# A change to a kernel

A Trainium2 kernel in raw Bass. Each change is traced through the code before it is run; then its result is given, and at the end why.

## The inputs

From the reference program:

~~~python
D_MODEL = 1024
BATCH = 1
SEQ = 256
DEPTH = 1
GRID_W = 64
CTX_LEN = 256
HEAD_DIM = 64
ROPE_THETA = 10000.0
NORM_EPS = 1e-6
Q_BLOCK = 128
DIFF_HEADS = 4
DIFF_V_DIM = 2 * HEAD_DIM
DIFF_WIDTH = DIFF_HEADS * DIFF_V_DIM
GQA_Q_HEADS = 8
GQA_KV_HEADS = 2
GQA_GROUP = GQA_Q_HEADS // GQA_KV_HEADS
GQA_WIDTH = GQA_Q_HEADS * HEAD_DIM
MIX_WIDTH = DIFF_WIDTH + GQA_WIDTH
GQA_KV_WIDTH = GQA_KV_HEADS * HEAD_DIM
IN_COLS = 3 * DIFF_WIDTH + GQA_WIDTH + 2 * GQA_KV_WIDTH
_IN_SPLITS = (DIFF_WIDTH, 2 * DIFF_WIDTH, 3 * DIFF_WIDTH,
              3 * DIFF_WIDTH + GQA_WIDTH, 3 * DIFF_WIDTH + GQA_WIDTH + GQA_KV_WIDTH)
PEER_HEADS = 8
PEER_N_KEYS = 128
PEER_N_EXPERTS = PEER_N_KEYS * PEER_N_KEYS
PEER_QUERY_DIM = 256
PEER_HALF = PEER_QUERY_DIM // 2
PEER_TOPK = 16
PEER_CHUNK = 128
DEPTH_2 = 2
MIX_WIDTH_2 = D_MODEL
FOURIER_WIDTH = MIX_WIDTH_2 // 2
N_HEADS = (MIX_WIDTH_2 - FOURIER_WIDTH) // HEAD_DIM
N_KV_HEADS = 2
KV_GROUP = N_HEADS // N_KV_HEADS
BLOCK = 128
def setup_inputs(seed=0):
    out = dict(first_inputs(seed))
    for name, value in second_inputs(seed + 1).items():
        if name != "x":
            out[name + "_2"] = value
    return out
def setup_inputs(seed=0):
    import zlib
    import numpy as np
    out = dict(_drawn_inputs(seed))
    spreads = {}
    factors = {'norm1_g': 8.0,
     'norm2_g': 8.0,
     'diff_lq1': 8.0,
     'diff_lq2': 3.224,
     'diff_subln_g': 7.713,
     'gqa_q_norm_g': 8.0,
     'gqa_k_norm_g': 8.0,
     'peer_wq': 3.511,
     'peer_subkeys': 3.488,
     'peer_u': 3.946,
     'peer_v': 3.521,
     'norm1_2': 3.694,
     'b_fourier_2': 3.774,
     'q_norm_2': 8.0,
     'k_norm_2': 8.0,
     'sink_2': 8.0,
     'g_fourier_out_2': 6.167,
     'g_attn_out_2': 5.327,
     'norm2_2': 5.524,
     'conv_b_2': 5.462}
    for name, (base, spread) in spreads.items():
        noise = np.random.default_rng([zlib.crc32(name.encode()), seed]).standard_normal(out[name].shape)
        drawn = base * np.exp(spread * noise) if base else spread * noise
        out[name] = __import__('jax').numpy.asarray(drawn.astype(out[name].dtype))
    for name, factor in factors.items():
        out[name] = (out[name] * factor).astype(out[name].dtype)
    return out
~~~

## The kernel

This version passes the check below. Parts that the changes do not touch are left out, as marked.

~~~python
from contextlib import ExitStack
import numpy as np
import concourse.bass as bass
from concourse import mybir
F32 = mybir.dt.float32
F32R = mybir.dt.float32r
U32 = mybir.dt.uint32
ALU = mybir.AluOpType
ACT = mybir.ActivationFunctionType
AX = mybir.AxisListType
P = 128
D = 1024
S = 256
# ... lines 14 to 33 left out
MOD_A = 4
MODA_ORDER = (0, 2, 1, 3)
MOD_B = 6
MOD_C = 2
IN1 = 5
OUT1 = 2
OUT_AT = MOD_A + IN1 + MOD_B
B1_SLOTS = OUT_AT + OUT1 + MOD_C
MODS = MOD_A + MOD_B + MOD_C
IN_PIECES = (4, 2, 4, 4, 4)
IN_SLOT = (4, 5, 7, 9, 11)
MODB_SLOT = (6, 8, 10, 12, 13, 14)
IP = sum(IN_PIECES)
def in_end(b):
    return sum(IN_PIECES[:b + 1])
UP = FF // 256
DOWN = (FT + 3) // 4
LSLOTS = 3 + 1 + 1 + 2 + UP + DOWN
assert LSLOTS % RING == 0
SLOT_WIDTH = {1: 2048, 3: 2048 + P, 4: 2048, LSLOTS - 1: 2048}
PIECE = 1024
PIECES = 3
SPLIT = [(0, 4), (1, 2), (2, 4), (5, 4), (6, 4)] + [(7 + j, 4) for j in range(UP)] \
    + [(7 + UP + j, min(4, FT - 4 * j)) for j in range(DOWN)]
WO_AT = [(5 + n, 2 * half + q) for half in range(2) for n in range(2) for q in range(2)]
PIECE_AT = [(j, q) for j, n in SPLIT if j < 5 for q in range(n)] + WO_AT \
    + [(j, q) for j, n in SPLIT if j > 6 for q in range(n)]
PL = len(PIECE_AT)
def slot_end(j):
    return max(p for p, (i, q) in enumerate(PIECE_AT) if i <= j) + 1
P_O, P_UP, P_DOWN = slot_end(2), slot_end(6), slot_end(6 + UP)
assert slot_end(5) == P_O + 6
assert PL % PIECES == 0
S_NORM1, S_NORM2 = 0, 8
TILES_AT = {(0, S_NORM2): 0, (1, S_NORM1): 8, (1, S_NORM2): 16}
MIX_TILES = ((0, 0, 5), (0, 1, 3), (1, 0, 5), (1, 1, 5))
MIX_BANK = ((2, 0), (6, 4))
SCORE_BANK = (0, 2, 0, 2, 0, 2, 0, 0)
NS = 16
GROUP = 4
SLOTS = (11, 12, 3, 0, 1, 2, 4, 5, 13, 14, 15, 6, 7)
KEPT = 4
GROUPS = TOPK // GROUP
STAGES = NC * PH
def place(n, k):
    return SLOTS[(TOPK * n + k) % len(SLOTS)]
def turn_of(n, k):
    return (TOPK * n + k) // len(SLOTS) + 1
LAST_USE = {at: g + 1 for g in range(TOPK * STAGES) for at in (SLOTS[g % len(SLOTS)],)}
ENDS = tuple(GROUP * (g + 1) for g in range(GROUPS))
LAST_ENDS = (4, 8, 10, 12, 13, 14, 15, 16)
CONST = dict(ident=128, c2=16, bmod=48, n1g=8, n2g=8, subg=1, sum4=2, lam=256, gqn=64, gkn=64,
             cos1=128, sin1=128, cos2=128, sin2=128, iota=16, mask=512, dfts=2 * DFT, fg=1024, fgc=8, fsym=3)
LPAR = dict(n1=8, n2=8, qn=64, kn=64, sink=8, gmix=8, bf=512, conv=FT * 8)
def offsets(widths):
    out, at = {}, 0
    for name, w in widths.items():
        out[name] = (at, w)
        at += w
    return out, at
CO, CW = offsets(CONST)
LO, LW = offsets(LPAR)
T_QK, T_BASE = 0, 10
L_AT, L_QK = 0, 4
L_TILES = 8
TB = 4
# ... lines 100 to 105 stand in the diff
MODB_PARTS = (2, 2, 2, 2, 2, 2, 2, 2, 3, 3, 3, 2, 0, 0, 0, 0)
UNIT_HEADS = ((0, 4, 1, 5, 2, 6, 3, 7), (4, 5, 6, 7, 0, 1, 2, 3))
OUT_ORDER = (4, 5, 6, 7, 0, 1, 2, 3)
QPAIRS = ((0, 1), (2, 3), (4, 5), (6,), (7,))
class Chain:
    def __init__(self, eng, sem, passed):
        self.eng, self.sem, self.passed, self.base, self.n = eng, sem, passed, 0, 0
    def run(self, ins, settle=False):
        ins.then_inc(self.sem, 1)
        self.n += 1
        self.eng.wait_ge(self.sem, self.base + self.n)
        if settle:
            self.eng.sem_inc(self.passed, 1)
    def enter(self, var, per):
        self.start, self.per = self.base + self.n, per
        self.base, self.n = self.start + var * per, 0
    def leave(self, trips):
        assert self.n == self.per, f"{self.n} steps, {self.per} declared"
        self.base, self.n = self.start + trips * self.per, 0
def program(nc, x, ctx, const, lpar, b1w, wq, sk, uv, lw, out):
    with ExitStack() as stack:
        def sb(name, shape, dt=F32):
            return stack.enter_context(nc.sbuf_tensor(name, shape, dt))
        def sem(name):
            return stack.enter_context(nc.semaphore(name))
        ring = sb("ring", [P, RING, SLOT])
        with nc.sbuf_tensor("arena", [P, 82 * 256], F32) as arena, nc.sbuf_tensor("hT", [P, KD, S], F32) as hT, \
                nc.sbuf_tensor("skb", [P, 2 * PH * NKEY], F32) as skb, nc.sbuf_tensor("wqb", [P, KD, 256], F32) as wqb:
            pass
        arena_r = sb("arena_r", [P, 82 * 256], F32R)
        hH = sb("hH", [P, KD, S], F32R)
        skb_r = sb("skb_r", [P, 2 * PH * NKEY], F32R)
        wqb_r = sb("wqb_r", [P, KD * 256], F32R)
        sil4 = sb("sil4", [P, KD, 4], F32R)
        xr = sb("xr", [P, NC, D])
        cst = sb("cst", [P, CW])
        lps = sb("lps", [P, LAYERS, LW])
        modrow = wqb[:, 0:4, :].rearrange("p a b -> p (a b)").rearrange("p (a b) -> p a b", a=2)
        sm = sb("sm", [P, 512])
        ids = sb("ids", [P, 2, TOPK], U32)
        pos = sb("pos", [P, 2, TOPK], U32)
        sidx = sb("sidx", [P, 2, TOPK], U32)
        wk = sb("wk", [P, 2 * P])
        fg2 = sb("fg2", [P, D])
        wq_kept = sb("wq_kept", [P, KD, 256])
        rot = sb("rot", [P, 4, NC * HD])
        ps = stack.enter_context(nc.psum_tensor("ps", [P, 8, 512], F32))
        def area(kb, *shape, of=arena):
            n = int(np.prod(shape))
            a = of[:, kb * 256:kb * 256 + n]
            if len(shape) == 2:
                return a.rearrange("p (a b) -> p a b", a=shape[0])
            if len(shape) == 3:
                return a.rearrange("p (a b c) -> p a b c", a=shape[0], b=shape[1])
            return a
        def con(name):
            at, w = CO[name]
            return cst[:, at:at + w]
        def lpv(l, name):
            at, w = LO[name]
            return lps[:, l, at:at + w]
        ident = con("ident")
        small_at = [0]
        def small(*shape):
            n = int(np.prod(shape))
            a = sm[:, small_at[0]:small_at[0] + n]
# ... lines 172 to 196 left out
        PT = area(32, 2, 2, 512)
# ... lines 198 to 305 left out
        sc_done, mx_ready, exp_done, probs_ready = (sem(n) for n in ("sc_done", "mx_ready", "exp_done", "probs_ready"))
        pt_done, pt_act, pv_done, pv_out = (sem(n) for n in ("pt_done", "pt_act", "pv_done", "pv_out"))
        gd_ready, gb_done, gb_out = sem("gd_ready"), sem("gb_done"), sem("gb_out")
        o_tile, o_out, wo_used, wo_out = sem("o_tile"), sem("o_out"), sem("wo_used"), sem("wo_out")
# ... lines 310 to 473 left out
                        cols_, k = slice(kk * 512, (kk + 1) * 512), 2 * q + kk
                        last = nc.scalar.activation(high_of(l, p)[:, cols_], piece_raw(p)[:, cols_], ACT.Copy,
                                                    scale=lpv(l, "gmix")[:, k:k + 1])
                    last.then_inc(w_hi, 1)
                    continue
                nc.scalar.activation(high_of(l, p), piece_raw(p), ACT.Copy).then_inc(w_hi, 1)
        def weight_rest(dve, l, *pieces):
            for p in pieces:
                dve.wait_ge(w_hi, l * PL + p + 1)
                if P_O <= p < P_UP:
                    for kk in range(2):
                        cols_, k = slice(kk * 512, (kk + 1) * 512), 2 * PIECE_AT[p][1] + kk
                        last = nc.vector.scalar_tensor_tensor(low_of(l, p)[:, cols_], piece_raw(p)[:, cols_],
                                                              lpv(l, "gmix")[:, k:k + 1],
                                                              high_of(l, p)[:, cols_].bitcast(F32),
                                                              ALU.mult, ALU.subtract)
                    last.then_inc(w_lo, 1)
                    continue
                nc.vector.tensor_tensor(low_of(l, p), piece_raw(p), high_of(l, p).bitcast(F32), ALU.subtract)\
                    .then_inc(w_lo, 1)
        def stile(g0, k):
            return ps[:, (0, 1, 2, 3, 6, 7, 0, 1)[k] if g0 == S_NORM1 else k, 0:S]
        def tiles_high(act, l, g0, dst, gain, tiles=range(KD)):
            for k in tiles:
                act.wait_ge(stile_done, TILES_AT[l, g0] + k + 1)
                nc.scalar.activation(dst[:, k, :], stile(g0, k), ACT.Copy, scale=gain[:, k:k + 1]).then_inc(hi_out, 1)
        def tiles_rest(dve, l, g0, dst, high, gain, tiles=range(KD)):
            for k in tiles:
                dve.wait_ge(hi_out, TILES_AT[l, g0] + k + 1)
                nc.vector.scalar_tensor_tensor(dst[:, k, :], stile(g0, k), gain[:, k:k + 1],
                                               high[:, k, :].bitcast(F32), ALU.mult, ALU.subtract).then_inc(lo_out, 1)
        def block_tile(c, k):
            if c == 0:
                return ps[:, k // 4, (k % 4) * P:(k % 4 + 1) * P]
            return ps[:, (2, 3, 6, 7)[k // 2], (k % 2) * P:(k % 2 + 1) * P]
        def block_high(act, c, tiles):
            for k in tiles:
                act.wait_ge(l1_tile, 3 + k // 2 if c else 1 + k // 4)
                nc.scalar.activation(hH[:, k, c * P:(c + 1) * P], block_tile(c, k), ACT.Copy, scale=lpv(0, "n1")[:, k:k + 1])\
                    .then_inc(l1_hi, 1)
        def block_rest(dve, c, tiles):
            for k in tiles:
                dve.wait_ge(l1_hi, KD + k - k % 2 + 2 if c else k - k % 4 + 4)
                nc.vector.scalar_tensor_tensor(hL_first[:, k, c * P:(c + 1) * P], block_tile(c, k), lpv(0, "n1")[:, k:k + 1],
                                               hH[:, k, c * P:(c + 1) * P].bitcast(F32), ALU.mult, ALU.subtract)\
                    .then_inc(l1_lo, 1)
        def mix_part(dst, i):
            half, c, bank = MIX_TILES[i]
            return dst[:, 4 * half:4 * half + 4, c * P:(c + 1) * P], ps[:, bank, :].rearrange("p (k n) -> p k n", k=4)
        def mix_high(act, l, i):
            dst, src = mix_part(mixH, i)
            act.wait_ge(mix_tile, l * 4 + i + 1)
            nc.scalar.activation(dst, src, ACT.Copy).then_inc(mix_hi, 1)
        def mix_rest(dve, l, i):
            dst, src = mix_part(mixL, i)
            dve.wait_ge(mix_hi, l * 4 + i + 1)
            nc.vector.tensor_tensor(dst, src, mix_part(mixH, i)[0].bitcast(F32), ALU.subtract).then_inc(mix_lo, 1)
        def units():
            return [(c, t) for c in range(NC) for t in UNIT_HEADS[c]]
        def act_pt(act, m):
            act.wait_ge(pt_done, m + 1)
            if m >= 2:
                act.wait_ge(pv_done, m - 1)
            for s in range(1 if units()[m][1] < DIFF else 2):
                last = nc.scalar.activation(PT[:, m % 2, s, :], ps[:, 4 + s, :], ACT.Copy)
            last.then_inc(pt_act, 1)
# ... lines 540 to 546 stand in the diff
                for s in range(2):
                    last = nc.scalar.activation(orow[:, c, t * P + s * HD:t * P + (s + 1) * HD],
                                                src[:, s * HD:(s + 1) * HD], ACT.Copy, scale=rz4[:, m % 4, s:s + 1])
            last.then_inc(pv_out, 1)
        def heads_norm1(dve, V, run, variance, newton, rotate, cos1, sin1, rt, piece):
            dve.wait_ge(sq_done, 2)
            run(V.tensor_reduce(ss[:, 0:16], sqq.rearrange("p c (h d) -> p (c h) d", d=HD), AX.X, ALU.add))
            run(V.tensor_reduce(ss[:, 16:24], sqk.rearrange("p c (h d) -> p (c h) d", d=HD), AX.X, ALU.add))
            variance(24, HD)
            piece(12)
            newton(24, 2)
            for raw, r0, nh, gain in ((gqraw, 0, 16, "gqn"), (gkraw, 16, 8, "gkn")):
                r3 = raw.rearrange("p c (h d) -> p (c h) d", d=HD)
                run(V.tensor_tensor(r3, r3, rstd[:, r0:r0 + nh].unsqueeze(2).broadcast_to([P, nh, HD]), ALU.mult))
                if r0 == 0:
                    piece(13)
                run(V.tensor_tensor(r3, r3, con(gain).unsqueeze(1).broadcast_to([P, nh, HD]), ALU.mult))
                if r0 == 0:
                    piece(14)
            for c in range(NC):
                run(V.tensor_copy(krow[:, c, 512:640], gkraw[:, c, :]))
                run(rotate(krow[:, 2 + c, 512:640], gkraw[:, 2 + c, :], cos1[:, c, :], sin1[:, c, :], 2, 2, rt))
                piece(15 + 2 * c)
                run(rotate(qrow[:, c, 512:1024], gqraw[:, c, :], cos1[:, c, :], sin1[:, c, :], 8, 2, rt))
                if c == 0:
                    piece(16)
        assert L_TILES % 2 == 0 and T_BASE % 2 == 0
        @block.sync
        def _(sp):
            head = CO["lam"][0]
            sp.dma_start(cst[:, 0:head], const[:, 0:head]).then_inc(const_in, 16)
            def b1_used(n):
                if n < MOD_A:
                    sp.wait_ge(a_raw, n + 1)
                    sp.wait_ge(a_lo, 2 * (n + 1))
                elif n in IN_SLOT:
                    sp.wait_ge(in_lo, in_end(IN_SLOT.index(n)))
                else:
                    sp.wait_ge(mod_sum, KD * (MODB_SLOT.index(n) + 1))
            def l_used(l, j):
                if j == 3:
                    sp.wait_ge(yt_done, l * 2 + 2)
                elif j == 4:
                    sp.wait_ge(l_yf, l * 2 + 2)
                else:
                    sp.wait_ge(w_lo, l * PL + slot_end(j))
            def load_layer(l, j):
                n = B1_SLOTS + j
                w = SLOT_WIDTH.get(j, SLOT)
                sp.dma_start(ring[:, n % RING, 0:w], lw[l, j, :, 0:w]).then_inc(slot_in[n % RING], 16)
            for n in range(B1_SLOTS):
                if n >= RING:
                    b1_used(n - RING)
                w = 2048 if n == IN_SLOT[1] else SLOT
                at = SLOT // 2 if n < MOD_A else 0
                if at:
                    sp.dma_start(ring[:, n, 0:at], b1w[n, :, 0:at]).then_inc(half_in[n], 16)
                sp.dma_start(ring[:, n % RING, at:w], b1w[n, :, at:w]).then_inc(slot_in[n % RING], 16)
                if n == 1:
                    sp.dma_start(ctxr, ctx.rearrange("(c p) d -> p c d", p=P)).then_inc(ctx_in, 16)
                    sp.dma_start(xr[:, :, :], x.rearrange("(c p) d -> p c d", p=P)).then_inc(x_in, 16)
                if n == MOD_A + 1:
                    sp.dma_start(cst[:, head:CW], const[:, head:CW]).then_inc(const2_in, 16)
                    sp.dma_start(g1b, const[:, CW:CW + D]).then_inc(g1_in, 16)
            sp.dma_start(lps[:, :, :], lpar.rearrange("l p n -> p l n")).then_inc(lpar_in, 16)
            sp.wait_ge(modcol_done, MOD_A + MOD_B)
# ... lines 613 to 681 left out
        def _(pe):
# ... lines 683 to 755 left out
                mod_parts(i, 4 + i)
            mod_cols(0, 6)
            mod_cols(1, 7)
            mod_raw(2, 4)
            pe.wait_ge(rows_ready, 1)
            norm1_tiles(0, 1, 2)
            mod_parts(2, 4)
            mod_raw(3, 5)
            norm1_tiles(3)
            mod_cols(2, 3)
            mod_parts(3, 5)
            pe.wait_ge(mod_out, 2)
            pe.wait_ge(n1_lo, 2)
            projected(0, (2, 3), False)
            mod_cols(3, 3, 8)
            projected(0, (0, 1))
            norm1_tiles(4, 5)
            pe.wait_ge(n1_lo, 4)
            projected(1, IN_CHUNKS[0])
            norm1_tiles(6, 7)
            pe.wait_ge(mod_out, MOD_A)
            for p, (b, q) in enumerate(IN_AT):
                if p < 2:
                    continue
                if b == 0:
                    pe.wait_ge(n1_lo, 2 * q + 2)
                elif q == 0 and b == 2:
                    pe.wait_ge(proj_act, 2)
                elif q == 0 and b == 3:
                    pe.wait_ge(proj_dve, 2)
                elif q == 0 and b == 4:
                    pe.wait_ge(proj_act, 6)
                projected(p, IN_CHUNKS[b])
                if b == 4 and q == 1:
                    pe.wait_ge(proj_act, 8)
                    mod_total(0, 4)
            pe.wait_ge(qk_ready, 1)
            pe.wait_ge(mod_out, MOD_A + 1)
            transposes(pe, T_QK, [[krow[:, j, k * P:(k + 1) * P] for j in range(4)] for k in range(5)]
                       + [[qrow[:, j, k * P:(k + 1) * P] for k in pair for j in range(NC)] for pair in QPAIRS], base=TURN_BANK)
            pe.wait_ge(tile_act, T_BASE // 2)
            pe.wait_ge(tile_dve, T_BASE // 2)
            def scores(m):
                c, t = units()[m]
                kt = min(t, 4)
                if m >= 2:
                    pe.wait_ge(exp_done, 2 * (m - 2) + 2)
                for s in range(2):
                    last = nc.tensor.matmul(ps[:, 2 * (m % 2) + s, :], qT[s * HD:(s + 1) * HD, t, c * P:(c + 1) * P],
                                            kT[s * HD:(s + 1) * HD, kt, :], start=True, stop=True)
                last.then_inc(sc_done, 1)
            def turn(m):
                c, t = units()[m]
                pe.wait_ge(probs_ready, m + 1)
                if m >= 1:
                    pe.wait_ge(pt_act, m)
                for s in range(1 if t < DIFF else 2):
                    src = Pd[:, m % 2, :] if t < DIFF else E[:, m % 2, s, :]
                    for kc in range(4):
                        last = nc.tensor.transpose(ps[:, 4 + s, kc * P:(kc + 1) * P], src[:, kc * P:(kc + 1) * P], ident)
                last.then_inc(pt_done, 1)
            def values(m):
                c, t = units()[m]
                pe.wait_ge(pt_act, m + 1)
                if m >= 2:
                    pe.wait_ge(pv_out, m - 1)
# ... lines 822 to 828 stand in the diff
                        for kc in range(4):
                            last = nc.tensor.matmul(ps[:, 6, at + s * HD:at + (s + 1) * HD],
                                                    PT[:, m % 2, s, kc * P:(kc + 1) * P],
                                                    vrow[:, kc, 512 + s * HD:512 + (s + 1) * HD],
                                                    start=(kc == 0), stop=(kc == 3))
                last.then_inc(pv_done, 1)
            def turned(c, blocks, bank):
                for k in blocks:
                    last = nc.tensor.transpose(ps[:, bank, (k % 4) * P:(k % 4 + 1) * P], orow[:, c, k * P:(k + 1) * P], ident)
                last.then_inc(o_tile, 1)
            def out_sums(n, bank, *steps):
                wait_slot(pe, OUT_AT + n)
                for i in steps:
                    k = OUT_ORDER[i]
                    last = nc.tensor.matmul(ps[:, bank, :], oT[:, k, :], out_weight(n, k), start=(i == 0),
                                            stop=(i == KD - 1), skip_group_check=True)
                if KD - 1 in steps:
                    last.then_inc(wo_used, 1)
            pe.wait_ge(const2_in, 16)
            pe.wait_ge(sil4_ready, 2)
            pe.wait_ge(proj_act, 10)
            scores(0)
            pe.wait_ge(proj_act, 12)
            scores(1)
# ... lines 853 to 860 stand in the diff
                    pe.wait_ge(mod_out, MOD_A + i)
                    mod_total(i, MODB_BANK[i - 1])
                if m == 10:
                    pe.wait_ge(pv_out, 8)
                    pe.wait_ge(mod_out, MOD_A + 5)
                    turned(0, range(4, KD), 7)
                elif m == 11:
                    pe.wait_ge(rows_ready, 2)
                    pe.wait_ge(o_out, 1)
                    turned(0, range(4), 7)
                elif m == 12:
                    pe.wait_ge(o_out, 2)
                    out_sums(0, 7, 0, 1)
                elif m == 13:
                    out_sums(0, 7, 2, 3)
                    pe.wait_ge(mod_out, MOD_A + MOD_B)
                    out_sums(1, 5, 0, 1)
                elif m == 14:
                    out_sums(1, 5, 2, 3)
                    out_sums(0, 7, 4, 5)
# ... lines 881 to 891 stand in the diff
                        pe.wait_ge(half_ready, c + 1)
                    elif k == 4:
                        pe.wait_ge(rows_ready, 3 + 2 * c)
                    last = nc.tensor.transpose(ps[:, banks[k // 4], (k % 4) * P:(k % 4 + 1) * P],
                                               xn2[c][:, k * P:(k + 1) * P], ident)
                    if k % 4 == 3:
                        last.then_inc(n2_done, 1)
            def queries(c, bank):
                for s in range(2):
                    for i in range(KD):
                        k = i // 2 + 4 * (i % 2)
                        if s == 0:
                            pe.wait_ge(n2_dve if i % 2 else n2_act, 4 * c + i // 2 + 1)
                        last = nc.tensor.matmul(ps[:, bank, s * P:(s + 1) * P], wqb[:, k, s * P:(s + 1) * P],
                                                hT[:, k, c * P:(c + 1) * P], start=(i == 0), stop=(i == KD - 1))
                return last
            def first_query(s, bank, places):
                for i in places:
                    k = i // 2 + 4 * (i % 2)
                    if s == 0:
                        pe.wait_ge(n2_dve if i % 2 else n2_act, i // 2 + 1)
                    last = nc.tensor.matmul(ps[:, bank, 0:P], wqb[:, k, s * P:(s + 1) * P], hT[:, k, 0:P],
                                            start=(i == 0), stop=(i == KD - 1))
                return last
            def first_keys(s, bank):
                pe.wait_ge(first_q_out, s + 1)
                nc.tensor.matmul(ps[:, bank, 0:NKEY], qTs[:, s, 0:P], skT[:, s, :], start=True, stop=True)\
                    .then_inc(first_s, 1)
            def key_sums(c):
                for s in range(2):
                    at = (2 * c + s) * NKEY
                    last = nc.tensor.matmul(ps[:, 1, at:at + NKEY], qTs[:, s, c * P:(c + 1) * P], skT[:, s, :],
                                            start=True, stop=True)
                return last
            def back_to_rows(c, banks):
                for half, bank in enumerate(banks):
                    for k in range(4):
                        last = nc.tensor.transpose(ps[:, bank, k * P:(k + 1) * P],
                                                   hT[:, 4 * half + k, c * P:(c + 1) * P], ident)
                    last.then_inc(row_done, 1)
            def cleared(*banks):
                for b in banks:
                    nc.tensor.matmul(ps[:, b, :], zero, cst[:, 0:512], start=True, stop=False, skip_group_check=True)
            norm2_tiles(0, (0, 1))
            pe.wait_ge(wq_in, 16)
            pe.wait_ge(pv_out, 16)
            first_query(0, 6, range(KD)).then_inc(first_q, 1)
            pe.wait_ge(wo_out, 2)
            first_query(1, 7, range(3))
# ... lines 941 to 949 stand in the diff
            pe.wait_ge(row_out, 1)
            turned(1, range(4), 0)
            pe.wait_ge(topk_read, 1)
            cleared(4, 5)
            pe.wait_ge(o_out, 4)
            out_sums(0, 2, 4, 5, 6, 7)
            out_sums(1, 3, 4, 5, 6, 7)
            mod_rows(MOD_A + MOD_B, 6)
            norm2_tiles(1, (0, 2))
            pe.wait_ge(wo_out, 4)
            queries(1, 3).then_inc(q_done, 1)
            pe.wait_ge(q_out, 1)
            pe.wait_ge(topk_read, 1)
            key_sums(1).then_inc(s_done, 1)
            back_to_rows(1, (0, 2))
            pe.wait_ge(row_out, 2)
            mod_cols(MOD_A + MOD_B, 7)
            mod_rows(MOD_A + MOD_B + 1, 6)
            def all_queries(h):
                if h <= KEPT:
                    pe.wait_ge(kept_in[h - 1], 16)
                else:
                    pe.wait_ge(wq_in, 16 * (h - KEPT + 1))
                head = kept_wq[h - 1] if h <= KEPT else wqb
                for s in range(2):
                    for k in range(KD):
                        last = nc.tensor.matmul(ps[:, 0, s * S:(s + 1) * S], head[:, k, s * P:(s + 1) * P], hT[:, k, :],
                                                start=(k == 0), stop=(k == KD - 1))
                last.then_inc(q_done, 1)
            def all_key_sums(h):
                pe.wait_ge(q_out, h + 1)
                pe.wait_ge(topk_read, 2 * h)
                for c in range(NC):
                    for s in range(2):
                        at = (2 * c + s) * NKEY
                        key = skT[:, 2 * h + s, :] if isinstance(h, int) else \
                            skT[:, bass.ds(2 * h + s, 1), :].rearrange("p a n -> p (a n)")
                        last = nc.tensor.matmul(ps[:, 1, at:at + NKEY], qTs[:, s, c * P:(c + 1) * P], key,
                                                start=True, stop=True)
                last.then_inc(s_done, 1)
            def keys(h):
                all_queries(h)
                all_key_sums(h)
            def experts(n, c, close=False, places=range(TOPK)):
                for k in places:
                    pe.wait_ge(diag_ready, TOPK * n + k + 1)
                    for b in range(2):
                        last = nc.tensor.matmul(ps[:, 4 + 2 * c + b, :], diag[:, k % 4, :],
                                                vrows[place(n, k)][:, b * 512:(b + 1) * 512], start=False,
                                                stop=(close and k == TOPK - 1), skip_group_check=True)
                    last.then_inc(pair_free, 1)
            experts(0, 0, places=range(GROUP))
            pe.wait_ge(row_out, 4)
            all_queries(1)
            mod_cols(MOD_A + MOD_B + 1, 3)
            experts(0, 0, places=range(GROUP, 2 * GROUP))
            all_key_sums(1)
            experts(0, 0, places=range(2 * GROUP, TOPK))
            pe.wait_ge(mod_out, MOD_A + MOD_B + 1)
            cleared(6, 7)
            experts(1, 1)
            keys(2)
            for i in range(1, PH - 2):
                experts(i * 2, 0)
                experts(i * 2 + 1, 1)
                keys(i + 2)
# ... lines 1016 to 1034 left out
            for l in range(LAYERS):
# ... lines 1036 to 1161 left out
                def lvalues(m):
# ... lines 1163 to 1165 left out
                    for g in range(2):
                        for kc in range(NC):
                            last = nc.tensor.matmul(ps[:, 4, g * HD:(g + 1) * HD],
                                                    PT2[:, m % 2, (2 * g + kc) * P:(2 * g + kc + 1) * P],
                                                    vrow2[:, kc, g * HD:(g + 1) * HD], start=(kc == 0), stop=(kc == 1))
                    last.then_inc(l_pv, 1)
                def turned(m):
# ... lines 1173 to 1175 left out
                    for g in range(2):
                        for kc in range(NC):
                            at = (2 * g + kc) * P
# ... lines 1179 to 1268 left out
        def _(act):
# ... lines 1270 to 1279 left out
            def roots(n, call):
                act.wait_ge(var_ready, call)
                nc.scalar.activation(root[:, 0:n], inv[:, 0:n], ACT.Sqrt).then_inc(root_done, 1)
# ... lines 1283 to 1300 left out
            roots(4, 1)
# ... lines 1302 to 1321 left out
            rows_high(4)
            in_high(act, 2)
            rows_high(5)
            in_high(act, 3)
            rows_high(6)
            rows_high(7)
            in_high(act, 4, 5, 6)
            def rows_out(b, j):
                src = ps[:, IN_BANK[b] + j, :]
                if b == 0:
                    nc.scalar.activation(krow[:, j, 0:512], src, ACT.Copy).then_inc(proj_act, 1)
                elif b == 1:
                    nc.scalar.activation(gkraw[:, j, :], src[:, 0:128], ACT.Copy)
                    nc.scalar.activation(vrow[:, j, 512:640], src[:, 128:256], ACT.Copy).then_inc(proj_act, 1)
                elif b == 2:
                    nc.scalar.activation(gqraw[:, j - 2, :], src, ACT.Copy).then_inc(proj_act, 1)
                else:
                    nc.scalar.activation(vrow[:, j, 0:512], src, ACT.Copy).then_inc(proj_act, 1)
            for j in range(2):
                rows_out(0, j)
            in_high(act, 7, 8)
            act.wait_ge(in_used, in_end(1))
            for j in range(4):
                rows_out(1, j)
            in_high(act, 9, 10, 11)
            act.wait_ge(in_used, in_end(2))
            for j in (2, 3):
                rows_out(2, j)
            act.wait_ge(proj_act, 8)
            nc.scalar.activation(sqk, gkraw, ACT.Square)
            nc.scalar.activation(sqq, gqraw, ACT.Square).then_inc(sq_done, 1)
            in_high(act, 12)
            roots(24, 2)
            in_high(act, 13, 14, 15, 16, 17)
            act.wait_ge(lam_sum, 1)
            nc.scalar.activation(lam[:, 0:2], lam[:, 2:4], ACT.Exp).then_inc(lam_exp, 1)
            act.wait_ge(in_used, IP)
            for j in range(4):
                rows_out(4, j)
            leave(act, ops_qk(), T_QK, 0, base=TURN_BANK)
            act.wait_ge(tile_done, T_BASE)
            def heads_in(call, blocks, bank, gain=1.0):
                act.wait_ge(o_tile, call)
                nc.scalar.activation(oT[:, blocks[0]:blocks[-1] + 1, :], ps[:, bank, :].rearrange("p (k n) -> p k n", n=P),
                                     ACT.Copy, scale=gain).then_inc(o_out, 1)
            for m, (c, t) in enumerate(units()):
                act.wait_ge(mx_ready, m + 1)
                if m >= 2:
                    act.wait_ge(pt_done, m - 1)
                for s in range(2):
                    nc.scalar.activation(E[:, m % 2, s, :], ps[:, 2 * (m % 2) + s, :], ACT.Exp,
                                         bias=nmx[:, m % 2, s:s + 1], scale=HD ** -0.5,
                                         accum_out=zs[:, m % 2, s:s + 1]).then_inc(exp_done, 1)
                if m >= 2:
                    act_rows(act, m - 2)
                if m >= 1:
                    act_pt(act, m - 1)
                if m == 8:
                    act.wait_ge(pv_out, 7)
                    nc.scalar.activation(head_sq[0], orow[:, 0, 0:512].rearrange("p (h d) -> p h d", d=P), ACT.Square)\
                        .then_inc(sq_done, 1)
                elif m == 10:
                    roots(4, 3)
                elif m == 11:
                    heads_in(1, range(4, KD), 7)
# ... lines 1387 to 1395 stand in the diff
                .then_inc(sq_done, 1)
            def norm2_in(c):
                act.wait_ge(n2_done, 2 * c + 1)
                for k in range(4):
                    nc.scalar.activation(hT[:, k, c * P:(c + 1) * P], ps[:, 0, k * P:(k + 1) * P], ACT.Identity,
                                         bias=modc[:, 24 + k, 0:1], scale=sc2[:, k:k + 1]).then_inc(n2_act, 1)
            def rows_in(c, banks):
                for half, bank in enumerate(banks):
                    act.wait_ge(row_done, 2 * c + half + 1)
                    nc.scalar.activation(hrow[:, c, half * 512:(half + 1) * 512], ps[:, bank, :], ACT.Copy)\
                        .then_inc(row_out, 1)
            def queries_in(c, bank, done, out_done):
                act.wait_ge(done, 1)
                nc.scalar.activation(qTs[:, :, c * P:(c + 1) * P],
                                     ps[:, bank, 0:S].rearrange("p (s n) -> p s n", s=2), ACT.Copy).then_inc(out_done, 1)
            def softmax(n, c):
# ... lines 1412 to 1418 stand in the diff
                act.wait_ge(first_q, s + 1)
                nc.scalar.activation(qTs[:, s, 0:P], ps[:, bank, 0:P], ACT.Copy).then_inc(first_q_out, 1)
            rows_in(0, (0, 7))
            heads_in(4, range(4), 0, con("subg"))
            softmax(0, 0)
            table(ACT.Sqrt)
            roots(1, 6)
            table(ACT.Gelu)
            mod_row_out(MOD_A + MOD_B, 6)
            norm2_in(1)
            queries_in(1, 3, q_done, q_out)
            rows_in(1, (0, 2))
            def query_out(h):
                act.wait_ge(q_done, h + 1)
                act.wait_ge(s_done, h)
                nc.scalar.activation(qTs[:, :, :], ps[:, 0, :].rearrange("p (s n) -> p s n", s=2), ACT.Copy)\
                    .then_inc(q_out, 1)
            def experts(n, c, ends=ENDS, groups=range(GROUPS)):
                for g in groups:
                    end, start = ends[g], ends[g - 1] if g else 0
                    act.wait_ge(dots_ready, TOPK * n + end)
                    part = slice(start, end)
                    nc.scalar.activation(gel[:, c, part], dots[:, c, part], ACT.Gelu).then_inc(gelu_done, 1)
                    act.wait_ge(w_ready, GROUPS * n + g + 1)
                    for k in range(start, end):
                        act.wait_ge(pair_free, TOPK * n + k - 3 + NS)
                        nc.scalar.activation(diag[:, k % 4, :], ident, ACT.Copy, scale=wts[:, c, k:k + 1])\
                            .then_inc(diag_ready, 1)
            experts(0, 0, groups=(0,))
            softmax(1, 1)
            table(ACT.Gelu)
            mod_row_out(MOD_A + MOD_B + 1, 6)
            query_out(1)
            experts(0, 0, groups=range(1, GROUPS))
            for i in range(PH - 2):
                softmax(i * 2 + 2, 0)
                experts(i * 2 + 1, 1)
                softmax(i * 2 + 3, 1)
                query_out(i + 2)
                experts(i * 2 + 2, 0)
            softmax(STAGES - 2, 0)
            experts(STAGES - 3, 1)
            softmax(STAGES - 1, 1)
            experts(STAGES - 2, 0)
            experts(STAGES - 1, 1, LAST_ENDS, (0, 1))
            act.wait_ge(l_par, 1)
            block_high(act, 0, range(KD))
            experts(STAGES - 1, 1, LAST_ENDS, range(2, len(LAST_ENDS)))
            def squares_of(c):
                act.wait_ge(wo_out, 6 + 2 * c)
                chain.run(nc.scalar.activation(sqx[:, c, :], xr[:, c, :], ACT.Square, accum_out=ss[:, c:c + 1]))
                act.sem_inc(sq_done, 1)
            weight_high(act, 0, 0, 1, 2)
            table(ACT.Sqrt)
            block_high(act, 1, range(4))
            weight_high(act, 0, 3)
            block_high(act, 1, range(4, KD))
            squares_of(0)
            squares_of(1)
            for l in range(LAYERS):
                off = l * (L_TILES // 2)
                if l:
                    tiles_high(act, l, S_NORM1, hH, lpv(l, "n1"), range(4))
                    weight_high(act, l, 2)
                    act.wait_ge(l_half, 2 * l + 2)
                    squares(xr, ss, 0, 1)
# ... lines 1485 to 1487 left out
                roots(2 if l else 4, l * 4 + 7)
                weight_high(act, l, 4)
                act.wait_ge(l_scale, l + 1)
                for b in range(3):
# ... lines 1492 to 1507 left out
                    if b == 1:
# ... lines 1509 to 1512 left out
                        roots(20, l * 4 + 8)
# ... lines 1514 to 1564 left out
                roots(4, l * 4 + 9)
# ... lines 1566 to 1569 left out
                roots(2, l * 4 + 10)
# ... lines 1571 to 1604 left out
        def _(dve):
# ... lines 1606 to 1745 left out
            def attn_max(m):
                dve.wait_ge(sc_done, m + 1)
                if m >= 2:
                    dve.wait_ge(exp_done, 2 * (m - 2) + 2)
                run(V.tensor_reduce(nmx[:, m % 2, :], ps[:, 2 * (m % 2):2 * (m % 2) + 2, :], AX.X, ALU.max))
                V.tensor_scalar(nmx[:, m % 2, :], nmx[:, m % 2, :], -(HD ** -0.5), None, ALU.mult).then_inc(mx_ready, 1)
            def attn_probs(m):
                c, t = units()[m]
                dve.wait_ge(exp_done, 2 * m + 2)
# ... lines 1755 to 2274 left out
~~~

## The check

Each version is built for the chip and then run in the instruction-level simulator with its race detector on. The run must end, and the outputs must be finite and agree with the reference within bounds. A version can fail by a data race, a semaphore race, a deadlock, NaN or inf, wrong values, a read of memory that it has not written, or a refusal by the build. The simulator fills memory that was never written with NaN and refuses most reads of bytes that still belong to an earlier tile.

## Change 1, to the kernel above

~~~diff
--- before.py
+++ after.py
@@ -100,6 +100,7 @@
 IN_CHUNKS = ((0, 1, 2, 3), (0, 1, 2, 3), (2, 3), (2, 3), (0, 1, 2, 3))
 IN_BANK = (4, 0, 2, 4, 0)
 TURN_BANK = 4
+LAST_VALUES = 3
 MODB_UNIT = (0, 2, 6, 9, 12)
 MODB_BANK = (7, 7, 7, 7, 5)
 MODB_EARLY = 21
@@ -540,7 +541,7 @@
         def act_rows(act, m):
             c, t = units()[m]
             act.wait_ge(pv_done, m + 1)
-            src = ps[:, 6, 256 * (m % 2):256 * (m % 2) + P]
+            src = ps[:, LAST_VALUES if m == 15 else 6, 256 * (m % 2):256 * (m % 2) + P]
             if t < DIFF:
                 last = nc.scalar.activation(orow[:, c, t * P:(t + 1) * P], src, ACT.Copy, scale=rz4[:, m % 4, 0:1])
             else:
@@ -822,7 +823,7 @@
                 at = 256 * (m % 2)
                 if t < DIFF:
                     for kc in range(4):
-                        last = nc.tensor.matmul(ps[:, 6, at:at + P], PT[:, m % 2, 0, kc * P:(kc + 1) * P],
+                        last = nc.tensor.matmul(ps[:, LAST_VALUES if m == 15 else 6, at:at + P], PT[:, m % 2, 0, kc * P:(kc + 1) * P],
                                                 vrow[:, kc, t * P:(t + 1) * P], start=(kc == 0), stop=(kc == 3))
                 else:
                     for s in range(2):
@@ -853,8 +854,9 @@
             for m in range(16):
                 if m + 2 < 16:
                     scores(m + 2)
-                turn(m)
-                if m >= 1:
+                if m < 15:
+                    turn(m)
+                if 1 <= m < 15:
                     values(m - 1)
                 if m in MODB_UNIT:
                     i = MODB_UNIT.index(m) + 1
@@ -881,11 +883,10 @@
                 elif m == 15:
                     out_sums(0, 7, 6, 7)
                     out_sums(1, 5, 4, 5, 6, 7)
+            turn(15)
+            values(14)
             values(15)
             turned(1, range(4, KD), 4)
-            pe.wait_ge(exp_done, 32)
-            pe.wait_ge(o_out, 3)
-            out_sums(0, 2, 0, 1)
             def norm2_tiles(c, banks):
                 for k in range(KD):
                     if k == 0:
@@ -941,9 +942,11 @@
             pe.wait_ge(sk_in, 16)
             first_keys(0, 1)
             first_query(1, 7, range(3, KD)).then_inc(first_q, 1)
-            out_sums(0, 2, 2)
+            pe.wait_ge(exp_done, 32)
+            pe.wait_ge(o_out, 3)
+            out_sums(0, 2, 0)
             first_keys(1, 5)
-            out_sums(0, 2, 3)
+            out_sums(0, 2, 1, 2, 3)
             back_to_rows(0, (0, 7))
             out_sums(1, 3, 0, 1, 2, 3)
             pe.wait_ge(rows_ready, 4)
@@ -1387,9 +1390,10 @@
                 elif m == 12:
                     heads_in(2, range(4), 7, con("subg"))
             table(ACT.Sqrt)
+            act_pt(act, 15)
             act_rows(act, 14)
-            act_pt(act, 15)
             act_rows(act, 15)
+            roots(1, 4)
             heads_in(3, range(4, KD), 4)
             act.wait_ge(pv_out, 16)
             nc.scalar.activation(head_sq[1], orow[:, 1, 0:512].rearrange("p (h d) -> p h d", d=P), ACT.Square)\
@@ -1412,7 +1416,6 @@
                 act.wait_ge(best_ready, n + 1)
                 nc.scalar.activation(prob[:, c, :], best[:, c, :], ACT.Exp, bias=pz[:, c, 0:1],
                                      accum_out=pz[:, c, 1:2]).then_inc(prob_done, 1)
-            roots(1, 4)
             norm2_in(0)
             roots(4, 5)
             for s, bank in enumerate((6, 7)):
~~~

### Trace

1. Hunks in diff order.
- `LAST_VALUES = 3` is a new constant, a PSUM bank.
- `act_rows` reads bank 3 rather than 6 when m == 15, on ACT.
- `values` writes bank 3 for m == 15, in its `t < DIFF` branch only.
- The PE unit loop drops `turn(15)` and `values(14)` from trip 15. They run after the loop, before `values(15)`.
- The waits `exp_done` 32 and `o_out` 3 and `out_sums(0, 2, 0, 1)` leave the place after `turned(1, range(4, KD), 4)`.
- The two waits return after `first_query(1, 7, range(3, KD))`. The bank 2 steps become 0, then 1, 2, 3.
- ACT runs `act_pt(act, 15)` before `act_rows(act, 14)`, and `roots(1, 4)` moves ahead of `heads_in(3, ...)`.

2. Which branch does unit 15 take? `UNIT_HEADS[1]` is (4,5,6,7,0,1,2,3), so unit 15 is c=1, t=3. With DIFF_HEADS = 4 and units 12 to 15 carrying t = 0 to 3, this is the branch that was edited. Reader and writer both use `at` = 256*(15%2) = 256, columns 256:384, one 2 KiB bank. The matmul output is legal there and ACT may read PSUM.

3. Bank 3 before the new write. `scores(15)` writes banks 2 and 3, since 2*(15%2) = 2. Their readers are `attn_max(15)` on DVE and `exp` on ACT. `values(15)` waits `pt_act` 16. That comes from `act_pt(15)`, which waits `pt_done` 16 from `turn(15)`, which waits `probs_ready` 16; `attn_probs(15)` waits `exp_done` 32. Exp itself waited `mx_ready` 16, after the max read. All reads of bank 3 precede the new write.

4. Bank 3 after the write. The next writer printed is `out_sums(1, 3, 0, 1, 2, 3)`. Before it PE passes `pe.wait_ge(pv_out, 16)`, raised by `act_rows(15)` after its read. The group at bank 3 opens with start at kc == 0 and is finished before `out_sums` starts its own at i == 0, so clearing the written bits harms nothing.

5. Bank 6 for `values(14)`. It writes columns 0:128 while `act_rows(13)` reads columns 256:384 of the same bank. Its own wait is only `pv_out` 13. Does anything stop the overlap? It also waits `pt_act` 15. On ACT trip 15 issues `act_rows(13)` and then `act_pt(14)`, and the Trainium skill's TensorE page calls the ScalarE queue strict FIFO. Issue order is not completion order in general, so more is worth finding: `turn(15)` precedes `values(14)`, and waits only `probs_ready` 16 and `pt_act` 15. The protection is therefore the ACT order, the same for units 2 to 13: `act_rows(m-1)` ahead of `act_pt(m)`. It is not weakened for m = 14.

6. For m = 15 that order is now reversed: `act_pt(15)` is ahead of `act_rows(14)`. With bank 6 still used, `values(15)` could write it during the `act_rows(14)` read, a `PSUM_COLLISION` by the Trainium skill's PSUM page. The write is in bank 3, so this hazard disappears. `first_query(0, 6, ...)` follows `pv_out` 16, past both row reads.

7. Bank 4 and PT. `turn(15)` writes only s=0, bank 4, after `pt_act` 15, which follows the bank 4 read of `act_pt(14)`. `act_pt(15)` overwrites PT[1] after `pv_done` 14, so `values(13)` is finished; PE issued it in trip 14 by `1 <= m < 15`. `values(14)` reads PT[0], written by `act_pt(14)`. `turned(1, range(4, KD), 4)` rewrites bank 4 after `pt_act` 16. It reads blocks 4 to 7 of row 1 from units 8 to 11, covered by `pv_out` 14 in `values(15)`.

8. Could the new handshake form a cycle? PE: trip 15 sums, `turn(15)`, `values(14)`, `values(15)`. ACT: `act_pt(15)` needs `turn(15)` and `values(13)`; `act_rows(14)` needs `values(14)`; `act_rows(15)` needs `values(15)`, which needs `act_pt(15)`, already run. No cycle. `turn`, `values` and both ACT helpers each run 16 times, so `pt_done`, `pt_act`, `pv_done` and `pv_out` all end at 16.

9. Removed waits before `norm2_tiles(0, (0, 1))`. Banks 0 and 1 were last read by exp(14), at `exp_done` 30. Does PE still know that? `probs_ready` 16 in `turn(15)` implies `exp_done` 32. Closed. The transposes do not read oT, so `o_out` 3 is not needed there.

10. `out_sums(0, 2, ...)` needs bank 2 free and oT blocks 4 to 7 of row 1. Both waits stand before step 0. The steps are 0, then 1, 2, 3, then 4, 5, 6, 7: each once, start only at step 0. Nothing printed writes bank 2 between; `first_keys(1, 5)` uses 5, `first_query` 6 and 7, `back_to_rows` 0 and 7. `norm2_tiles(1, (0, 2))` follows the finished sum as before, with the DVE lines behind its waits left out.
`heads_in(3)` reads bank 4; `cleared(4, 5)` comes after `o_out` 3. Its write to oT follows `o_tile` 3, issued after the c=0 sums.

11. `roots(1, 4)` now precedes `heads_in(3)` and the `head_sq[1]` square. It waits `var_ready` 4. If DVE waited for that square first, ACT and DVE would stop. The call numbers point elsewhere: `roots(4, 3)` follows the four head squares of chunk 0, `roots(4, 5)` has width 4 for chunk 1, and `roots(1, 4)` has width 1, a row norm of chunk 0. That norm needs the residual from `wo_used` 2, which PE raises in trip 15 before `turn(15)`. The DVE lines are left out, so this is inference and not proof.

12. PE side of that dependency: `norm2_tiles(0)` waits `half_ready` 1, likely fed by `root_done` 4. ACT reaches `roots(1, 4)` after `act_rows(15)`, which PE has already served. `norm2_in(0)` comes after `heads_in(3)`, whose `o_tile` 3 PE issued before the norm transposes. First keys need `first_q_out`, which ACT gives after `roots(4, 5)`, unchanged.

13. Does the earlier root expose memory? DVE may now write `xn2[0]` while ACT fills oT or `head_sq[1]`. The addresses are left out. If `xn2[0]` shared bytes with `head_sq[1]`, the DVE norm write would precede the call 5 sum in a version that passes, so the squares would be lost. oT is likewise read by PE after `xn2[0]` was written. Overlap looks unlikely. `root` is rewritten by `roots(4, 5)` only after `var_ready` 5. `table(ACT.Sqrt)` still precedes both roots, and Copy is in every table set.

14. Weighing. No printed access loses its order. The riskiest new access is the `values(15)` write into bank 3, closed by `pe.wait_ge(pt_act, m + 1)` through `probs_ready` and `exp_done`; its exit is closed by `pe.wait_ge(pv_out, 16)`. The remaining doubt is the unprinted DVE order around `var_ready` 4, where a deadlock would be the failure. The forecast is a pass.

Verdict before the run: it passes the check (chance of passing: 84 in 100).

### Result

The version passed the check. It also gave the right result on a Trainium2 chip.

## Why change 1 passed

A near version failed with a data race:

~~~text
PsumBankConflict: PSUM bank conflict (core 0): Activation READ(ps) and the earlier PE WRITE(ps) both use PSUM bank 6, partitions 0-31, and nothing orders them: the earlier instruction is PE instruction #790 and engine Activation is only synchronized with PE instructions through #786.
Prior Instruction I-2491 :  PE Matmult out=[dt.float32@ps_set+3328:[[4096, 128], [1, 128]]] in=[dt.float32@arena_set+17152:[[20992, 128], [1, 128]], dt.float32@arena_set+9600:[[20992, 128], [1, 128]]] start_tensor_calc=False stop_tensor_calc=True tile_size=(128, 128) tile_position=(0, 0)  update:S[pv_done]++1
[cut]
~~~

From that version to this one:

~~~diff
--- before.py
+++ after.py
@@ -101,4 +101,5 @@
 IN_BANK = (4, 0, 2, 4, 0)
 TURN_BANK = 4
+LAST_VALUES = 3
 MODB_UNIT = (0, 2, 6, 9, 12)
 MODB_BANK = (7, 7, 7, 7, 5)
@@ -541,5 +542,5 @@
             c, t = units()[m]
             act.wait_ge(pv_done, m + 1)
-            src = ps[:, 6, 256 * (m % 2):256 * (m % 2) + P]
+            src = ps[:, LAST_VALUES if m == 15 else 6, 256 * (m % 2):256 * (m % 2) + P]
             if t < DIFF:
                 last = nc.scalar.activation(orow[:, c, t * P:(t + 1) * P], src, ACT.Copy, scale=rz4[:, m % 4, 0:1])
@@ -823,5 +824,5 @@
                 if t < DIFF:
                     for kc in range(4):
-                        last = nc.tensor.matmul(ps[:, 6, at:at + P], PT[:, m % 2, 0, kc * P:(kc + 1) * P],
+                        last = nc.tensor.matmul(ps[:, LAST_VALUES if m == 15 else 6, at:at + P], PT[:, m % 2, 0, kc * P:(kc + 1) * P],
                                                 vrow[:, kc, t * P:(t + 1) * P], start=(kc == 0), stop=(kc == 3))
                 else:
~~~

The place most easily broken is the tail on ACT, where `act_pt(act, 15)` now runs before `act_rows(act, 14)`. `values(15)` waits `pt_act` 16 and `pv_out` 14. The first is raised by `act_pt(15)` and the second covers only `act_rows(13)`. Nothing therefore orders the unit 15 matmuls against the unit 14 row read.

In the near version both used bank 6. The message names a PE write at `ps_set+3328`. That is 6 × 512 + 256, so bank 6 from column 256, with `update:S[pv_done]++1`: the last matmul of `values(15)`. Activation is synchronized through PE #786, which fits the end of `values(14)`, since four matmuls later is #790. The read is not printed; it is likely `act_rows(14)`, columns 0:128.

`LAST_VALUES if m == 15 else 6` moves both the write and its reader to bank 3, leaving bank 6 to unit 14. Bank 3 is free because `turn(15)` waits `probs_ready` 16, which follows `exp_done` 32, and its next printed writer stands behind `pe.wait_ge(pv_out, 16)`.

The deciding rule is from the Trainium skill's PSUM page: two engines must not access one bank and quadrant at once, even in disjoint columns. The message applies it. In the kernel before the change, `act_rows(14)` ahead of `act_pt(15)` gave the order.

The trace in hindsight. The forecast was right. Step 6 decided it: "`values(15)` could write it during the `act_rows(14)` read" is the near version's conflict, and steps 3 and 4 close bank 3 on entry and exit.

Step 5 names "units 2 to 13"; unit 1 has the same protection.

Steps 11 and 12 rest on left-out DVE lines, step 9 partly so, and step 13 is a guess about unprinted addresses. The pass settles the doubt about `roots(1, 4)` ahead of `heads_in(3, ...)`: no deadlock, and no reported overlap between `xn2[0]` and `head_sq[1]` or oT in the simulator. The right result on the chip fits this, though it does not show where those buffers lie.

To carry over. When a handshake such as `act_pt` is moved ahead of a PSUM read on the same engine, check which bank the released matmul writes: the old order may have been the only protection for that read, and disjoint columns of one bank do not help.
